# A change to a kernel

A Trainium2 kernel in raw Bass. Each change is traced through the code before it is run; then its result is given, and at the end why.

## The inputs

From the reference program:

~~~python
D_MODEL = 1024
BATCH = 1
SEQ = 512
DEPTH = 1
EPS = 1e-6
D_FF = 4 * D_MODEL
M_HEADS = 4
M_DV = D_MODEL // 8
M_DQK = M_DV // 2
M_CONV = 5
M_CHUNK = 128
A_HEADS = 4
A_NOPE = D_MODEL // 8
A_ROPE = D_MODEL // 16
A_DV = D_MODEL // 8
A_DH = A_NOPE + A_ROPE
Q_LORA = D_MODEL // 4
KV_LORA = D_MODEL // 8
ROPE_THETA = 10000.0
Q_BLOCK = 128
M_QK_W = M_HEADS * M_DQK
M_V_W = M_HEADS * M_DV
N_GATES = 4 * M_HEADS
D_MIX = M_HEADS * M_DV + A_HEADS * A_DV
IN_WIDTHS = (M_QK_W, M_QK_W, M_V_W, M_V_W, N_GATES, Q_LORA, KV_LORA, A_ROPE)
D_IN = M_QK_W * 2 + M_V_W * 2 + N_GATES + Q_LORA + KV_LORA + A_ROPE
MIX_WIDTH = D_MODEL
RET_HEADS = 4
RET_DK = MIX_WIDTH // (2 * RET_HEADS)
RET_DV = MIX_WIDTH // (2 * RET_HEADS)
RET_WIDTH = RET_HEADS * RET_DV
RET_CHUNK = 128
DIFF_HEADS = 4
DIFF_DQK = MIX_WIDTH // (4 * DIFF_HEADS)
DIFF_DV = 2 * DIFF_DQK
DIFF_WIDTH = DIFF_HEADS * DIFF_DV
IN_COLS = sum(IN_SPLITS)
IN_OFFSETS = [int(o) for o in np.cumsum(IN_SPLITS)[:-1]]
def setup_inputs(seed=0):
    out = dict(first_inputs(seed))
    for name, value in second_inputs(seed + 1).items():
        if name != "x":
            out[name + "_2"] = value
    return out
def setup_inputs(seed=0):
    import zlib
    import numpy as np
    out = dict(_drawn_inputs(seed))
    spreads = {}
    factors = {'g_mix_norm': 3.108,
     'conv_b': 23.535,
     'g_mlstm_out': 4.918,
     'g_cq': 8.0,
     'g_ckv': 8.0,
     'g_q': 8.0,
     'g_k': 8.0,
     'norm_mix_g_2': 3.096,
     'diff_subln_g_2': 34.26,
     'norm_ffn_g_2': 22.719,
     'final_norm_g_2': 7.124,
     'g_ffn_norm': 3.625}
    for name, (base, spread) in spreads.items():
        noise = np.random.default_rng([zlib.crc32(name.encode()), seed]).standard_normal(out[name].shape)
        drawn = base * np.exp(spread * noise) if base else spread * noise
        out[name] = __import__('jax').numpy.asarray(drawn.astype(out[name].dtype))
    for name, factor in factors.items():
        out[name] = (out[name] * factor).astype(out[name].dtype)
    return out
~~~

## The kernel

This version passes the check below. Parts that the changes do not touch are left out, as marked.

~~~python
from contextlib import ExitStack
import numpy as np
import concourse.bass as bass
from concourse import mybir
F32 = mybir.dt.float32
BF16 = mybir.dt.bfloat16
U32 = mybir.dt.uint32
I32 = mybir.dt.int32
ALU = mybir.AluOpType
ACT = mybir.ActivationFunctionType
AX = mybir.AxisListType
P = 128
T = 512
NT = T // P
D = 1024
KD = D // P
EPS = 1e-6
H = 4
DQK = 64
DV = 128
NC = T // P
# ... lines 22 to 30 left out
RET_DK = 128
DIFF_D = 64
P_HEADS = 8
TOPK = 16
N_KEYS = 128
LAMBDA_INIT = 0.2
CW = 512
FF_GROUPS = D_FF // CW
EX_GROUPS = N_KEYS // 4
RING = 4
CONSTS = {}
# ... lines 42 to 52 left out
    intra = np.where(rel[None] >= 0, np.exp(gamma_log[:, None, None] * np.maximum(rel[None], 0.0)), 0.0)
# ... lines 54 to 59 left out
    at, cols = 0, []
# ... lines 61 to 65 left out
    return np.concatenate(cols, axis=1)
TABLE = constant_table()
GAMMA = [float(1.0 - 2.0 ** (-5.0 - h)) for h in range(H)]
CDEC = [g ** P for g in GAMMA]
# ... lines 70 to 76 left out
        self.eng, self.sem, self.n = eng, sem, 0
    def did(self, instruction):
        instruction.then_inc(self.sem, 1)
        self.n += 1
    def wait(self):
        self.eng.wait_ge(self.sem, self.n)
def build(nc, ins, out):
    ctx = ExitStack()
    with ctx:
        def sbuf(name, shape, dt=F32):
            return ctx.enter_context(nc.sbuf_tensor(name, shape, dt))
        def sem(name):
            return ctx.enter_context(nc.semaphore(name))
        x_sb = sbuf("x_sb", [P, NT, D])
        consts = sbuf("consts", [P, TABLE.shape[1]])
        ring = sbuf("ring", [P, RING, 4096])
        split = sbuf("split", [P, 2, 2, 4096], BF16)
        arena = sbuf("arena", [P, 20480])
# ... lines 95 to 97 left out
        u_split = sbuf("u_split", [P, 2, 4096], BF16)
        ps = ctx.enter_context(nc.psum_tensor("ps", [P, 8, 512], F32))
        def const(name, **dims):
            at, n = CONSTS[name]
            a = consts[:, at:at + n]
            return a.rearrange("p (%s) -> p %s" % (" ".join(dims), " ".join(dims)), **dims) if dims else a
        ident = const("ident")
        iota = const("iota")
        mask = [const("mask_fw"), const("mask_bw")]
        def bank(i):
            return ps[:, i, :]
        def part(base, at, *shape, dt=F32):
            n = 1
            for s in shape:
                n *= s
            words = n if dt is not BF16 else n // 2
            a = base[:, at:at + words]
            if dt is not F32:
                a = a.bitcast(dt)
            if len(shape) > 1:
                names = "abcd"[:len(shape)]
                a = a.rearrange("p (%s) -> p %s" % (" ".join(names), " ".join(names)),
                                **dict(zip(names, shape)))
            return a
        split_words = split[:, :, :, :].rearrange("p s h n -> p (s h n)").bitcast(F32)
# ... lines 123 to 125 left out
        lam_in = bcast[:, 144:400].rearrange("p (a b) -> p a b", a=4)
# ... lines 127 to 130 left out
        rstd = small[:, 64:96]
# ... lines 132 to 139 left out
        row_nmax = small[:, 224:256]
        row_sum = small[:, 256:288]
        row_inv = small[:, 288:320]
        lam = small[:, 320:328]
# ... lines 144 to 185 left out
        xT_hi = part(arena, 4096, KD, T, dt=BF16)
        xT_lo = part(arena, 6144, KD, T, dt=BF16)
# ... lines 188 to 192 left out
        rqT = part(arena, 8192, H, T)
        rkT = part(arena, 10240, H, T)
        rv = part(arena, 12288, NT, H * DV)
        rg = part(arena, 14336, NT, H * DV)
# ... lines 197 to 212 stand in the diff
        top_i = arena[:, 1024:2048].bitcast(U32).rearrange("p (t g k) -> p t g k", t=NT, g=2 * P_HEADS)
        top_f = part(arena, 2048, NT, 2 * P_HEADS, TOPK)
# ... lines 215 to 232 left out
        HB = 8
# ... lines 234 to 242 left out
        SORTED, EARLY, PRE = 6, 10, 11
        pre_rows = part(arena, 18432, 2, D)
        u_words = u_split[:, :, :].rearrange("p h n -> p (h n)")
        pre_split = u_words[:, 0:4 * D].rearrange("p (b h n) -> p b h n", b=2, h=2)
# ... lines 247 to 265 left out
        ssq_done, rstd_done = sem("ssq_done"), sem("rstd_done")
        xn_done, turned, turned_hi, turned_lo = sem("xn_done"), sem("turned"), sem("turned_hi"), sem("turned_lo")
        mm_done, mm_out = sem("mm_done"), sem("mm_out")
        w_hi, w_lo, w_used = sem("w_hi"), sem("w_lo"), sem("w_used")
# ... lines 270 to 282 left out
        att_scores, att_max, att_exp, att_turned, att_out, att_pv, att_norm = (
            sem(f"att_{n}") for n in ("scores", "max", "exp", "turned", "out", "pv", "norm"))
# ... lines 285 to 291 stand in the diff
        key_scores, key_tops, cands, picks_top, places = (
# ... lines 293 to 301 left out
        pre_hi, pre_lo = sem("pre_hi"), sem("pre_lo")
        pre_in, pre_across, pre_stored = ([sem(f"pre_{n}{b}") for b in range(2)] for n in ("in", "across", "stored"))
# ... lines 304 to 308 left out
        y2_ready = sem("y2_ready")
        ff_sq = sem("ff_sq")
        S_OUT, S_FF, S_IN2, S_OUT2, S_WQ, S_EX = 0, 2, 18, 25, 27, 31
        TURN = {"mix": 0, "latent": 8, "out": 11, "ffn": 19, "mix2": 27, "out2": 35, "peer": 43}
# ... lines 313 to 318 stand in the diff
            return 16 * rounds + 16 + (16 if j4 == 0 else 0)
        def ring_chunk(j, cols=CW):
            return ring[:, j % RING, 0:KD * cols].rearrange("p (k n) -> p k n", k=KD)
        def chunk_here(eng, j):
            eng.wait_ge(ring_in[j % RING], 16 if j < RING else arrived(j % RING, j // RING))
        def high(s2, k):
            return split[:, s2, 0, :].rearrange("p (k n) -> p k n", k=k)
        def low(s2, k):
# ... lines 327 to 353 left out
        def _(sp):
# ... lines 355 to 398 left out
            def load_ff2(g, slot):
                sp.dma_start(ring[:, slot, :], w_ff2[bass.ds(g, 1)].rearrange("g p n -> (g p) n")).then_inc(ring_in[slot], 16)
            sp.wait_ge(mm_done, 16)
            load_ff1(0, 3)
            sp.wait_ge(proj_done, NT)
            load_ff1(1, 0)
# ... lines 405 to 412 stand in the diff
            def pre_turn(n):
                b = n % 2
                if n >= 2:
                    sp.wait_ge(pre_stored[b], 16 * (n // 2))
                sp.wait_ge(pre_lo, n + 1)
                for h in range(2):
                    sp.dma_start_transpose(pre_turned[:, b, h, :, :], pre_split[:, b, h, :]).then_inc(pre_across[b], 16)
            def pre_store(n):
                b = n % 2
# ... lines 422 to 439 stand in the diff
                if m == 14:
                    load, g = load_ff2, 7
                sp.wait_ge(w_lo, m)
                load(g, m % RING)
                pre_steps(m)
# ... lines 445 to 457 stand in the diff
            def load_u(g):
# ... lines 459 to 461 left out
            def load_turned(g):
                for b in range(2):
                    sp.wait_ge(pre_stored[b], 32 * (g + 1))
                sp.dma_start(ring[:, g % RING, :].bitcast(BF16), turned_dram[g, :, :]).then_inc(ring_in[g % RING], 16)
# ... lines 466 to 475 left out
            def turn_rows(half):
# ... lines 477 to 485 stand in the diff
            for n in range(16):
                store_gates(n)
                if n == 3:
                    sp.wait_ge(ex_a, 4 * 7)
                    load_turned(10)
# ... lines 491 to 543 left out
        def _(pool):
# ... lines 545 to 554 left out
            def inverse_rms(n, width, ssq_count, at=0):
                c = slice(at, at + n)
                pool.wait_ge(ssq_done, ssq_count)
                own.did(pool.tensor_scalar(mean_eps[:, c], sumsq[:, c], 1.0 / width, EPS, ALU.mult, ALU.add))
                own.wait()
                pool.tensor_tensor(rstd[:, c], mean_eps[:, c], minus_half[:, 0:n], ALU.pow).then_inc(rstd_done, 1)
# ... lines 561 to 577 left out
            def split_low(s, s4):
                pool.wait_ge(w_hi, s + 1)
                pool.tensor_tensor(split[:, s4 % 2, 1, :], ring[:, (s4 + 5) % RING, :], split[:, s4 % 2, 0, :], ALU.subtract).then_inc(w_lo, 1)
            def pre_low(n, b):
                pool.wait_ge(pre_hi, n + 1)
                pool.tensor_tensor(pre_split[:, b, 1, :], pre_rows[:, b, :], pre_split[:, b, 0, :], ALU.subtract).then_inc(pre_lo, 1)
# ... lines 584 to 586 left out
            with pool.Fori(0, 3) as i:
                for m in range(4):
                    split_low(4 * i + 3 + m, (3 + m) % 4)
                    for b in range(2):
                        pre_low(i * 8 + (2 * m + b), b)
            for s in range(15, 19):
                split_low(s, s % 4)
# ... lines 594 to 618 stand in the diff
                four = [P, P_HEADS, TOPK, TOPK]
                pool.tensor_tensor(cand[:, t % 2, :, :, :], top_v[:, t, 0::2, :].unsqueeze(3).to_broadcast(four),
                                   top_v[:, t, 1::2, :].unsqueeze(2).to_broadcast(four), ALU.add).then_inc(cands, 1)
# ... lines 622 to 624 left out
            def v_low(s, slot, s2):
                pool.wait_ge(w_hi, s + (S_EX + 1))
                pool.tensor_tensor(split[:, s2, 1, :], ring[:, slot, :], split[:, s2, 0, :], ALU.subtract).then_inc(w_lo, 1)
# ... lines 628 to 645 left out
        def _(act):
            own = Steps(act, own_a)
            squares = Steps(act, ssq_done)
            def sum_squares(src, spare, column):
                if squares.n:
                    squares.wait()
                squares.did(act.activation(spare, src, ACT.Square, accum_out=sumsq[:, column:column + 1]))
# ... lines 653 to 718 left out
            def split_high(s, s4, rounds):
                j4 = (s4 + 5) % RING
                act.wait_ge(ring_in[j4], arrived(j4, rounds))
                act.wait_ge(w_used, s - 1)
                act.activation(split[:, s4 % 2, 0, :], ring[:, j4, :], ACT.Copy).then_inc(w_hi, 1)
# ... lines 724 to 753 left out
            def pre_highs(n2):
                for b in range(2):
                    pre_high(n2, b)
# ... lines 757 to 773 left out
            split_high(17, 1, 5)
            pre_highs(14)
            split_high(18, 2, 5)
            pre_highs(15)
            for t in range(NT):
# ... lines 779 to 822 stand in the diff
                act.wait_ge(mm_out, MM["wq"] - NT + t + 1)
                sum_squares(x_sb[:, t, :], ps[:, 6:8, :].rearrange("p a b -> p (a b)"), t)
            for b in range(4):
                act.wait_ge(keys_turned, b + 1)
                act.activation(keysT[:, 4 * b:4 * b + 4, :], bank(4 + b % 2).rearrange("p (g n) -> p g n", g=4), ACT.Copy).then_inc(keys_out, 1)
# ... lines 828 to 842 left out
            def gate_step(n):
# ... lines 844 to 846 left out
                at = HB * (n % 4)
# ... lines 848 to 927 left out
        def _(pe):
# ... lines 929 to 1098 left out
            def linear_chunk(s, done_before, feature_rows, hi=xT_hi, lo=xT_lo):
                pe.wait_ge(w_hi, s + 1)
                pe.wait_ge(w_lo, s + 1)
                wh, wl = high(s % 2, KD), low(s % 2, KD)
                for r in range(4):
                    n = done_before + r
                    pe.wait_ge(mm_out, n - 1)
                    at = slice(r * P, (r + 1) * P)
                    if feature_rows:
                        mm = three_pass(bank(2 + n % 2), lambda k: wh[:, k, at], lambda k: wl[:, k, at],
                                        lambda k: hi[:, k, :], lambda k: lo[:, k, :], KD)
                    else:
                        mm = three_pass(bank(2 + n % 2), lambda k: hi[:, k, at], lambda k: lo[:, k, at],
                                        lambda k: wh[:, k, :], lambda k: wl[:, k, :], KD)
                    mm.then_inc(mm_done, 1)
                pe.wait_ge(mm_done, done_before + 4)
                pe.sem_inc(w_used, 1)
# ... lines 1116 to 1135 left out
            def ff_down(g, par, s, s2):
# ... lines 1137 to 1140 left out
                for b in range(8):
                    t, c = divmod(b, 2)
                    rows_, cols = slice(t * P, (t + 1) * P), slice(c * 512, (c + 1) * 512)
# ... lines 1144 to 1155 left out
            ff_down(6, 0, 16, 0)
            ff_down(7, 1, 17, 1)
# ... lines 1158 to 1231 stand in the diff
            for c in range(2):
                linear_chunk(S_OUT2 + c, MM["out2"] + 4 * c, False, y2T_hi, y2T_lo)
# ... lines 1234 to 1244 left out
            def half_query(n):
# ... lines 1246 to 1250 left out
                at = slice((n % 4) * P, (n % 4 + 1) * P)
# ... lines 1252 to 1350 left out
        def _(dve):
# ... lines 1352 to 1379 left out
            R = slice(0, ROWS)
            DIR = (slice(0, H), slice(32, 32 + H))
# ... lines 1382 to 1629 left out
            def norm_rows(rstd_count):
                dve.wait_ge(rstd_done, rstd_count)
                for t in range(NT):
                    dve.tensor_scalar(xn[:, t, :], x_sb[:, t, :], rstd[:, t:t + 1], None, ALU.mult).then_inc(xn_done, 1)
# ... lines 1634 to 1646 left out
            def ff_accumulate(g):
                for b in range(8):
                    t, c = divmod(b, 2)
                    dve.wait_ge(ff_b, 8 * g + b + 1)
                    dst = x_sb[:, t, c * 512:(c + 1) * 512]
# ... lines 1652 to 1662 left out
            own.did(dve.tensor_scalar(gains[64:P, G_Y2:G_Y2 + KD], gains[64:P, G_Y2:G_Y2 + KD], 1.0 - LAMBDA_INIT, None, ALU.mult))
# ... lines 1664 to 1708 stand in the diff
                    if i >= 2:
                        dve.wait_ge(dif_turned, i - 1)
# ... lines 1711 to 1762 stand in the diff
                for g in range(groups):
                    own.did(dve.max(best(g)[:, 0:8], values(g)))
                own.wait()
                for g in range(groups):
                    own.did(dve.max_index(index(g)[:, 0:8], best(g)[:, 0:8], values(g)))
# ... lines 1768 to 1772 left out
                for g in range(groups):
                    step = dve.max_index(index(g)[:, 8:16], best(g)[:, 8:16], rest(g))
# ... lines 1775 to 1782 left out
            for t in range(NT):
                for half in range(2):
                    g0 = 4 * half
                    if t or half:
                        dve.wait_ge(picks_top, 2 * t + half)
# ... lines 1788 to 1793 stand in the diff
            own.wait()
# ... lines 1795 to 1797 left out
            dve.tensor_tensor(pick_g.rearrange("p t (h k) -> p t h k", h=P_HEADS), pick_v,
                              pick_v[:, :, :, 0:1].to_broadcast([P, NT, P_HEADS, TOPK]), ALU.subtract).then_inc(gate_in, 1)
# ... lines 1800 to 1802 left out
            for t in range(NT):
# ... lines 1804 to 1809 left out
                for match, pick in ((match0, pick_1), (match1, pick_2)):
                    step = dve.tensor_reduce(pick[:, t, :].rearrange("p (h k) -> p h k", h=P_HEADS), match, AX.X, ALU.add)
# ... lines 1812 to 1883 left out
            with dve.Fori(0, 6) as i:
                live_hidden(2 * i + 20, 2 * i + 20, 0, i * 16 + 176)
                expert_add(2 * i + 19)
                live_hidden(2 * i + 21, 2 * i + 21, 1, i * 16 + 176)
# ... lines 1888 to 1894 stand in the diff
                add_one(31, 2 * t + 1)
# ... lines 1896 to 1914 left out
~~~

## The check

Each version is built for the chip and then run in the instruction-level simulator with its race detector on. The run must end, and the outputs must be finite and agree with the reference within bounds. A version can fail by a data race, a semaphore race, a deadlock, NaN or inf, wrong values, a read of memory that it has not written, or a refusal by the build. The simulator fills memory that was never written with NaN and refuses most reads of bytes that still belong to an earlier tile.

## Change 1, to the kernel above

~~~diff
--- before.py
+++ after.py
@@ -197,16 +197,16 @@
         dqT = part(arena, 16384, H, T)
         dkT = part(arena, 0, H, T)
         dv2 = part(arena, 2048, NT, H, DV)
-        y2 = part(arena, 4096, NT, D)
-        ret_in = part(split_words, 0, 2, NC, P)
-        ret_k = part(split_words, 1024, 2, NC, P)
-        ret_q = part(split_words, 2048, 2, NC, P)
-        ret_s = part(split_words, 3072, 3, P)
-        spare_row = part(split_words, 3456, P)
+        y2 = part(u_split[:, :, :].rearrange("p h n -> p (h n)").bitcast(F32), 0, NT, D)
+        ret_in = part(arena, 0, 2, NC, P)
+        ret_k = part(arena, 1024, 2, NC, P)
+        ret_q = part(arena, 16384, 2, NC, P)
+        ret_s = part(arena, 17408, 3, P)
+        spare_row = part(arena, 17792, P)
         dif = part(arena, 18432, 2, 2, T)
-        difT = part(arena, 8192, 2, T)
-        dif_sq = part(arena, 9216, P)
-        lam_t = part(arena, 9344, 2, DIFF_D)
+        difT = part(arena, 14336, 2, T)
+        dif_sq = part(consts, 2 * P, P)
+        lam_t = part(consts, 3 * P, 2, DIFF_D)
         y2T_hi = part(arena, 10240, KD, T, dt=BF16)
         y2T_lo = part(arena, 12288, KD, T, dt=BF16)
         top_v = part(arena, 0, NT, 2 * P_HEADS, TOPK)
@@ -285,7 +285,7 @@
         ff_a, ff_relu, ff_hi, ff_lo, ff_b, ff_add = (sem(f"ff_{n}") for n in ("a", "relu", "hi", "lo", "b", "add"))
         ret_scores, ret_kturned, ret_a, ret_kd, ret_qx, ret_kv, ret_state, ret_o, ret_y = (
             sem(f"ret_{n}") for n in ("scores", "kturned", "a", "kd", "qx", "kv", "state", "o", "y"))
-        rg_silu, lam_sums, lam_exp = sem("rg_silu"), sem("lam_sums"), sem("lam_exp")
+        lam_sums, lam_exp = sem("lam_sums"), sem("lam_exp")
         dif_scores, dif_max, dif_exp, dif_probs, dif_turned, dif_out, dif_pv, dif_y = (
             sem(f"dif_{n}") for n in ("scores", "max", "exp", "probs", "turned", "out", "pv", "y"))
         keys_in, keys_turned, keys_out = sem("keys_in"), sem("keys_turned"), sem("keys_out")
@@ -313,6 +313,15 @@
         TURN_LO = {"out": 0, "ffn": 8, "mix2": 16, "out2": 24, "peer": 32}
         MM = {"z": 0, "out": 16, "in2": 24, "out2": 52, "wq": 60}
         Z_ORDER = (0, 3, 1, 2)
+        IN2_ORDER = (4, 5, 6, 0, 1, 2, 3)
+        SOON = 17
+        LATE_LOADS = (19, 20, 21)
+        LATE_PAIRS = ((20,), (21,), ())
+        def in2_place(c, r):
+            return (dqT[:, r, :], dkT[:, r, :], dv2[:, r, :, :].rearrange("p h v -> p (h v)"),
+                    rqT[:, r, :], rkT[:, r, :], rv[:, r, :], rg[:, r, :])[c]
+        def dif_share(i):
+            return 12 + 276 * i // (H * NT)
         def z_width(c):
             return CW if c < 3 else TAIL
         def arrived(j4, rounds):
@@ -405,8 +414,6 @@
             peer_u = ins["peer_u_2"][0].rearrange("(p j) d -> p (j d)", p=P)
             peer_v = ins["peer_v_2"][0].rearrange("(p j) d -> p (j d)", p=P)
             def pre_load(n):
-                if n >= 4 * PRE:
-                    return
                 if n >= 2:
                     sp.wait_ge(pre_lo, n - 1)
                 sp.dma_start(pre_rows[:, n % 2, :], peer_u[:, n * D:(n + 1) * D]).then_inc(pre_in[n % 2], 16)
@@ -422,18 +429,19 @@
                 sp.wait_ge(pre_across[b], 32 * (n // 2) + 32)
                 sp.dma_start(turned_dram[n // 4, :, n % 4 * 2 * D:(n % 4 + 1) * 2 * D],
                              pre_turned[:, b, :, :, :].rearrange("p h k e -> p (h k e)")).then_inc(pre_stored[b], 16)
+            def pre_pair(p, more):
+                for n in (2 * p, 2 * p + 1):
+                    pre_turn(n)
+                    if more:
+                        pre_load(n + 2)
+                pre_store(2 * p)
+                pre_store(2 * p + 1)
             def pre_steps(m):
                 if m == 3:
                     pre_load(0)
                     pre_load(1)
-                if 4 <= m < 4 + 2 * PRE:
-                    n = 2 * (m - 4)
-                    pre_turn(n)
-                    pre_load(n + 2)
-                    pre_turn(n + 1)
-                    pre_load(n + 3)
-                    pre_store(n)
-                    pre_store(n + 1)
+                if 4 <= m < 4 + SOON:
+                    pre_pair(m - 4, m < 3 + SOON)
             for m in range(1, 15):
                 i, r = divmod(m - 1, 4)
                 load, g = ((load_ff2, 2 * i), (load_ff1, 2 * i + 2), (load_ff2, 2 * i + 1), (load_ff1, 2 * i + 3))[r]
@@ -445,13 +453,13 @@
             w_in_2 = ins["w_in_2"][0].rearrange("(p k) n -> p k n", k=KD)
             w_out_2 = ins["w_out_2"][0].rearrange("(p k) n -> p k n", k=KD)
             peer_wq = ins["peer_wq_2"][0].rearrange("(k p) n -> p k n", k=KD)
-            later = [(w_in_2, c) for c in range(7)] + [(w_out_2, c) for c in range(2)] + [(peer_wq, c) for c in range(4)]
+            later = [(w_in_2, c) for c in IN2_ORDER] + [(w_out_2, c) for c in range(2)] + [(peer_wq, c) for c in range(4)]
             for s, (w, c) in enumerate(later, S_IN2):
                 sp.wait_ge(w_lo, s - 3)
                 sp.dma_start(ring_chunk(s + 5), w[:, :, c * CW:(c + 1) * CW]).then_inc(ring_in[(s + 5) % RING], 16)
                 pre_steps(s - 3)
                 if s == 28:
-                    sp.wait_ge(y2_ready, NT * H)
+                    sp.wait_ge(y2_ready, 2 * NT * H)
                     sp.dma_start(keys, ins["peer_subkeys_2"][0].rearrange("h a n d -> n (h a) d")).then_inc(keys_in, 16)
             def load_rows(table, g, slot):
                 sp.dma_start(ring[:, slot, :], table[:, bass.ds(g * (4 * D), 4 * D)]).then_inc(ring_in[slot], 16)
@@ -477,9 +485,17 @@
                 for h in range(2):
                     sp.dma_start_transpose(turned_u[:, h, 2 * half:2 * half + 2, :, :].rearrange("p j k e -> p (j k) e"),
                                            u_split[:, h, half * 2 * D:(half + 1) * 2 * D]).then_inc(u_across[half], 16)
-            for g in range(RING):
-                sp.wait_ge(w_lo, 28 + g)
-                load_turned(g)
+            sp.wait_ge(dif_turned, H * NT)
+            pre_load(2 * SOON)
+            pre_load(2 * SOON + 1)
+            for p in range(SOON, 2 * PRE):
+                pre_pair(p, p < 2 * PRE - 1)
+                if p in LATE_LOADS:
+                    g = LATE_LOADS.index(p)
+                    sp.wait_ge(w_lo, 28 + g)
+                    load_turned(g)
+            sp.wait_ge(w_lo, 31)
+            load_turned(3)
             for g in range(RING, EARLY):
                 sp.wait_ge(ex_a, 4 * (g - RING) + 4)
                 load_turned(g)
@@ -594,25 +610,53 @@
                 for b in range(2):
                     pre_low(2 * (s - 3) + b, b)
             inverse_rms(NT, D, 36)
-            for s in range(19, 25):
-                split_low(s, s % 4)
-                for b in range(2):
-                    pre_low(2 * (s - 3) + b, b)
-            split_low(25, 1)
-            pool.wait_ge(w_used, 25)
-            pool.wait_ge(mm_out, MM["out2"])
-            for h in range(H):
+            split_low(19, 3)
+            for b in range(2):
+                pre_low(2 * (SOON - 1) + b, b)
+            split_low(20, 0)
+            split_low(21, 1)
+            def split_low_quarters(s):
+                pool.wait_ge(w_hi, s + 1)
+                for q in range(4):
+                    cols = slice(q * 1024, (q + 1) * 1024)
+                    low_done = pool.tensor_tensor(split[:, s % 2, 1, cols], ring[:, (s + 5) % RING, cols], split[:, s % 2, 0, cols], ALU.subtract)
+                low_done.then_inc(w_lo, 1)
+            def decayed_queries(h):
                 if h >= 2:
                     pool.wait_ge(ret_o, h - 1)
                 pool.tensor_tensor(ret_q[:, h % 2, :, :], rqT[:, h, :].rearrange("p (c i) -> p c i", c=NC),
                                    const("cross", h=H, i=P)[:, h, :].unsqueeze(1).to_broadcast([P, NC, P]), ALU.mult).then_inc(ret_qx, 1)
-            inverse_rms(NT * H, RET_DK, 52)
+            for s in (22, 23, 24):
+                split_low_quarters(s)
+            pool.wait_ge(mm_out, MM["in2"] + 16)
+            pool.wait_ge(dif_scores, 2 * H * NT)
+            decayed_queries(0)
+            decayed_queries(1)
+            split_low_quarters(25)
+            inverse_rms(NT * H, DV, 52, 16)
+            decayed_queries(2)
+            inverse_rms(NT, RET_DK, 56, 0)
+            decayed_queries(3)
+            for h in range(1, H):
+                inverse_rms(NT, RET_DK, 56 + 4 * h, h * NT)
             split_low(26, 2)
-            inverse_rms(NT * H, DV, 68, 16)
+            def pre_late(p):
+                for b in range(2):
+                    n = 2 * p + b
+                    pool.wait_ge(pre_in[b], 16 * p + 16)
+                    pool.wait_ge(pre_across[b], 32 * p)
+                    pool.tensor_copy(pre_split[:, b, 0, :], pre_rows[:, b, :]).then_inc(pre_hi, 1)
+                    pre_low(n, b)
+            pool.wait_ge(turned, TURN["out2"] + KD)
+            pre_late(SOON)
             split_low(27, 3)
+            pre_late(SOON + 1)
             inverse_rms(NT, D, 72)
+            pre_late(SOON + 2)
             for s in range(28, 31):
                 split_low(s, s % 4)
+                for p in LATE_PAIRS[s - 28]:
+                    pre_late(p)
             def sums(t):
                 if t >= 2:
                     pool.wait_ge(picks_top, 2 * t - 2)
@@ -779,44 +823,60 @@
                 act.wait_ge(ff_add, 8 * (FF_GROUPS - 1) + 2 * t + 4)
                 sum_squares(x_sb[:, t, :], ps[:, 6:8, :].rearrange("p a b -> p (a b)"), t)
             turned_high("mix2", G_MIX2)
-            for s in range(19, 26):
-                split_high(s, s % 4, (s + 5) // 4)
-                if s < 25:
-                    pre_highs(s - 3)
-            kdec = const("kdec")
-            for i in range(H + 1):
-                if i < H:
-                    act.wait_ge(ret_kturned, i + 1)
-                    if i >= 2:
-                        act.wait_ge(ret_kv, i - 1)
-                    act.activation(ret_k[:, i % 2, :, :], bank(1).rearrange("p (c d) -> p c d", c=NC), ACT.Copy, scale=kdec[:, i:i + 1]).then_inc(ret_kd, 1)
-                if i == 0:
-                    act.activation(rg, rg, ACT.Silu).then_inc(rg_silu, 1)
-                if i >= 1:
-                    h = i - 1
-                    act.wait_ge(ret_y, h + 1)
-                    for t in range(NT):
-                        sum_squares(y2[:, t, h * DV:(h + 1) * DV], spare_row, t * H + h)
+            split_high(19, 3, 6)
+            pre_highs(SOON - 1)
             act.wait_ge(lam_sums, 1)
             act.activation(lam[:, 2:4], lam[:, 0:2], ACT.Exp).then_inc(lam_exp, 1)
-            for i in range(H * NT + 1):
-                if i < H * NT:
-                    n_keys = (i % NT + 1) * P
-                    for m in range(2):
-                        act.wait_ge(dif_max, 2 * i + m + 1)
-                        act.activation(dif[:, i % 2, m, 0:n_keys], dif[:, i % 2, m, 0:n_keys], ACT.Exp, bias=row_nmax[:, 2 * i + m:2 * i + m + 1],
-                                       accum_out=row_sum[:, 2 * i + m:2 * i + m + 1]).then_inc(dif_exp, 1)
-                if i == 4:
-                    split_high(26, 2, 7)
-                if i >= 3:
-                    n = i - 3
-                    h, q = divmod(n, NT)
-                    act.wait_ge(dif_y, n + 1)
-                    sum_squares(y2[:, q, 512 + h * DV:512 + (h + 1) * DV], dif_sq, 16 + q * H + h)
-            for n in (14, 15):
+            split_high(20, 0, 6)
+            split_high(21, 1, 6)
+            def in2_out(n):
+                act.wait_ge(mm_done, MM["in2"] + n + 1)
+                act.activation(in2_place(*divmod(n, 4)), bank(2 + n % 2), ACT.Silu if n >= 24 else ACT.Copy).then_inc(mm_out, 1)
+            def dif_squares(n):
                 h, q = divmod(n, NT)
                 act.wait_ge(dif_y, n + 1)
-                sum_squares(y2[:, q, 512 + h * DV:512 + (h + 1) * DV], dif_sq, 16 + q * H + h)
+                sum_squares(y2[:, q, 512 + h * DV:512 + (h + 1) * DV], dif_sq, 16 + n)
+            for i in range(H * NT):
+                n_keys = (i % NT + 1) * P
+                for m in range(2):
+                    act.wait_ge(dif_max, 2 * i + m + 1)
+                    act.activation(dif[:, i % 2, m, 0:n_keys], dif[:, i % 2, m, 0:n_keys], ACT.Exp, bias=row_nmax[:, 2 * i + m:2 * i + m + 1],
+                                   accum_out=row_sum[:, 2 * i + m:2 * i + m + 1]).then_inc(dif_exp, 1)
+                if i == 0:
+                    act.wait_ge(mm_out, MM["in2"] + 12)
+                    split_high(22, 2, 6)
+                if i == 6:
+                    split_high(23, 3, 7)
+                if i == 11:
+                    split_high(24, 0, 7)
+                for n in range(12):
+                    if dif_share(i) <= 24 * n + 23 < dif_share(i + 1):
+                        in2_out(12 + n)
+                if i >= 3:
+                    dif_squares(i - 3)
+            kdec = const("kdec")
+            def decayed_keys(i):
+                act.wait_ge(ret_kturned, i + 1)
+                if i >= 2:
+                    act.wait_ge(ret_kv, i - 1)
+                act.activation(ret_k[:, i % 2, :, :], bank(1).rearrange("p (c d) -> p c d", c=NC), ACT.Copy, scale=kdec[:, i:i + 1]).then_inc(ret_kd, 1)
+            def ret_squares(h):
+                act.wait_ge(ret_y, h + 1)
+                for t in range(NT):
+                    sum_squares(y2[:, t, h * DV:(h + 1) * DV], spare_row, h * NT + t)
+            decayed_keys(0)
+            dif_squares(13)
+            split_high(25, 1, 7)
+            dif_squares(14)
+            dif_squares(15)
+            act.wait_ge(dif_pv, H * NT)
+            in2_out(24)
+            for i in range(1, H):
+                decayed_keys(i)
+                in2_out(24 + i)
+                ret_squares(i - 1)
+            ret_squares(H - 1)
+            split_high(26, 2, 7)
             turned_high("out2", G_Y2, y2T_hi)
             split_high(27, 3, 8)
             for t in range(NT):
@@ -1158,74 +1218,118 @@
             pe.wait_ge(xn_done, 3 * NT)
             turn_features("mix2", xn)
             pe.wait_ge(turned_lo, TURN_LO["mix2"] + KD)
-            for c in range(7):
-                linear_chunk(S_IN2 + c, MM["in2"] + 4 * c, c in (0, 1, 4, 5))
-            pe.wait_ge(mm_out, MM["out2"])
-            for i in range(H + 1):
-                if i < H:
-                    if i >= 1:
-                        pe.wait_ge(ret_a, i)
-                        pe.wait_ge(ret_kd, i)
-                    for c in range(NC):
-                        mm = pe.matmul(bank(0)[:, c * P:(c + 1) * P], rkT[:, i, c * P:(c + 1) * P], rqT[:, i, c * P:(c + 1) * P], start=True, stop=True)
-                    mm.then_inc(ret_scores, 1)
-                    for c in range(NC):
-                        mm = pe.transpose(bank(1)[:, c * P:(c + 1) * P], rkT[:, i, c * P:(c + 1) * P], ident)
-                    mm.then_inc(ret_kturned, 1)
-                if i >= 1:
-                    h = i - 1
-                    pe.wait_ge(ret_a, h + 1)
-                    pe.wait_ge(ret_qx, h + 1)
-                    pe.wait_ge(ret_state, h + 1)
-                    if h >= 1:
-                        pe.wait_ge(ret_y, h)
-                    for c in range(NC):
-                        dst = bank(5)[:, c * P:(c + 1) * P]
-                        mm = pe.matmul(dst, ret_in[:, h % 2, c, :], rv[:, c, h * DV:(h + 1) * DV], start=True, stop=c == 0)
-                        if c >= 1:
-                            mm = pe.matmul(dst, ret_q[:, h % 2, c, :], ret_s[:, c - 1, :], start=False, stop=True)
-                    mm.then_inc(ret_o, 1)
-                if i < H:
-                    pe.wait_ge(ret_kd, i + 1)
-                    if i >= 1:
-                        pe.wait_ge(ret_state, i)
-                    for c in range(NC - 1):
-                        mm = pe.matmul(bank(4)[:, c * P:(c + 1) * P], ret_k[:, i % 2, c, :], rv[:, c, i * DV:(i + 1) * DV], start=True, stop=True)
-                    mm.then_inc(ret_kv, 1)
+            for c in range(3):
+                linear_chunk(S_IN2 + c, MM["in2"] + 4 * c, c < 2)
+            def in2_matmuls(first, last):
+                for m in range(first, last):
+                    n, step = divmod(m, 24)
+                    c, r = divmod(n, 4)
+                    s = S_IN2 + 3 + c
+                    if step == 0:
+                        if r == 0:
+                            pe.wait_ge(w_hi, s + 1)
+                            pe.wait_ge(w_lo, s + 1)
+                        pe.wait_ge(mm_out, MM["in2"] + 11 + n)
+                    p, k = divmod(step, KD)
+                    at = slice(r * P, (r + 1) * P)
+                    w, x = (high, low, high)[p](s % 2, KD), (xT_hi, xT_hi, xT_lo)[p]
+                    if c < 2:
+                        mm = pe.matmul(bank(2 + n % 2), w[:, k, at], x[:, k, :], start=step == 0, stop=step == 23)
+                    else:
+                        mm = pe.matmul(bank(2 + n % 2), x[:, k, at], w[:, k, :], start=step == 0, stop=step == 23)
+                    if step == 23:
+                        mm.then_inc(mm_done, 1)
+                    if step == 4 and r == 0 and c >= 1:
+                        pe.wait_ge(mm_done, MM["in2"] + 12 + n)
+                        pe.sem_inc(w_used, 1)
             def dif_score(i):
                 h, q = divmod(i, NT)
                 if i >= 2:
                     pe.wait_ge(dif_max, 2 * (i - 1))
                 for m in range(2):
                     at = slice(m * DIFF_D, (m + 1) * DIFF_D)
-                    pe.matmul(bank(2 * (i % 2) + m)[:, 0:(q + 1) * P], dqT[at, h, q * P:(q + 1) * P], dkT[at, h, 0:(q + 1) * P],
+                    pe.matmul(bank(4 * (i % 2) + m)[:, 0:(q + 1) * P], dqT[at, h, q * P:(q + 1) * P], dkT[at, h, 0:(q + 1) * P],
                               start=True, stop=True).then_inc(dif_scores, 1)
-            pe.wait_ge(ret_a, H)
-            pe.wait_ge(ret_kd, H)
+            def dif_turn(n):
+                pe.wait_ge(dif_probs, n + 1)
+                if n >= 1:
+                    pe.wait_ge(dif_out, n)
+                for k in range(n % NT + 1):
+                    mm = pe.transpose(bank(6)[:, k * P:(k + 1) * P], dif[:, n % 2, 0, k * P:(k + 1) * P], ident)
+                mm.then_inc(dif_turned, 1)
+            def dif_value(n):
+                h, q = divmod(n, NT)
+                pe.wait_ge(dif_out, n + 1)
+                if n >= 1:
+                    pe.wait_ge(dif_y, n)
+                for k in range(q + 1):
+                    mm = pe.matmul(bank(7)[:, 0:DV], difT[:, n % 2, k * P:(k + 1) * P], dv2[:, k, h, :], start=k == 0, stop=k == q)
+                mm.then_inc(dif_pv, 1)
+            in2_matmuls(0, dif_share(0))
+            pe.wait_ge(mm_out, MM["in2"] + 12)
             dif_score(0)
-            for i in range(H * NT + 2):
+            for i in range(H * NT):
+                at = dif_share(i)
                 if i + 1 < H * NT:
                     dif_score(i + 1)
-                if 1 <= i <= H * NT:
-                    n = i - 1
-                    q = n % NT
-                    pe.wait_ge(dif_probs, n + 1)
-                    pe.wait_ge(ret_state, H)
-                    pe.wait_ge(ret_y, H)
-                    if n >= 2:
-                        pe.wait_ge(dif_out, n - 1)
-                    for k in range(q + 1):
-                        mm = pe.transpose(bank(4 + n % 2)[:, k * P:(k + 1) * P], dif[:, n % 2, 0, k * P:(k + 1) * P], ident)
-                    mm.then_inc(dif_turned, 1)
+                in2_matmuls(at, at + 6)
+                if i >= 1:
+                    dif_turn(i - 1)
+                in2_matmuls(at + 6, at + 12)
                 if i >= 2:
-                    n = i - 2
-                    h, q = divmod(n, NT)
-                    pe.wait_ge(dif_out, n + 1)
-                    if n >= 2:
-                        pe.wait_ge(dif_y, n - 1)
-                    for k in range(q + 1):
-                        mm = pe.matmul(bank(6 + n % 2)[:, 0:DV], difT[:, n % 2, k * P:(k + 1) * P], dv2[:, k, h, :], start=k == 0, stop=k == q)
-                    mm.then_inc(dif_pv, 1)
+                    dif_value(i - 2)
+                in2_matmuls(at + 12, dif_share(i + 1))
+            def ret_score(i):
+                if i >= 1:
+                    pe.wait_ge(ret_a, i)
+                    pe.wait_ge(ret_kd, i)
+                for c in range(NC):
+                    mm = pe.matmul(bank(0)[:, c * P:(c + 1) * P], rkT[:, i, c * P:(c + 1) * P], rqT[:, i, c * P:(c + 1) * P], start=True, stop=True)
+                mm.then_inc(ret_scores, 1)
+                for c in range(NC):
+                    mm = pe.transpose(bank(1)[:, c * P:(c + 1) * P], rkT[:, i, c * P:(c + 1) * P], ident)
+                mm.then_inc(ret_kturned, 1)
+            def ret_value(h):
+                pe.wait_ge(ret_a, h + 1)
+                pe.wait_ge(ret_qx, h + 1)
+                pe.wait_ge(ret_state, h + 1)
+                if h >= 1:
+                    pe.wait_ge(ret_y, h)
+                for c in range(NC):
+                    dst = bank(5)[:, c * P:(c + 1) * P]
+                    mm = pe.matmul(dst, ret_in[:, h % 2, c, :], rv[:, c, h * DV:(h + 1) * DV], start=True, stop=c == 0)
+                    if c >= 1:
+                        mm = pe.matmul(dst, ret_q[:, h % 2, c, :], ret_s[:, c - 1, :], start=False, stop=True)
+                mm.then_inc(ret_o, 1)
+            def ret_update(i):
+                pe.wait_ge(ret_kd, i + 1)
+                if i >= 1:
+                    pe.wait_ge(ret_state, i)
+                for c in range(NC - 1):
+                    mm = pe.matmul(bank(4)[:, c * P:(c + 1) * P], ret_k[:, i % 2, c, :], rv[:, c, i * DV:(i + 1) * DV], start=True, stop=True)
+                mm.then_inc(ret_kv, 1)
+            dif_turn(H * NT - 1)
+            in2_matmuls(288, 296)
+            pe.wait_ge(mm_out, MM["in2"] + 24)
+            pe.wait_ge(dif_max, 2 * H * NT)
+            ret_score(0)
+            in2_matmuls(296, 304)
+            dif_value(H * NT - 2)
+            ret_update(0)
+            in2_matmuls(304, 312)
+            dif_value(H * NT - 1)
+            in2_matmuls(312, 320)
+            for i in range(1, H):
+                at = 320 + 64 * (i - 1) // 3
+                ret_score(i)
+                in2_matmuls(at, at + 7)
+                ret_value(i - 1)
+                in2_matmuls(at + 7, at + 14)
+                ret_update(i)
+                in2_matmuls(at + 14, 320 + 64 * i // 3)
+            pe.wait_ge(mm_done, MM["out2"])
+            pe.sem_inc(w_used, 1)
+            ret_value(H - 1)
             pe.wait_ge(y2_ready, 2 * NT * H)
             turn_features("out2", y2)
             pe.wait_ge(turned_lo, TURN_LO["out2"] + KD)
@@ -1664,45 +1768,48 @@
             own.wait()
             norm_rows(5)
             turned_low("mix2", G_MIX2)
-            for n in range(28):
-                c, r = divmod(n, 4)
+            own.did(dve.tensor_tensor(lam_t, lam_in[:, 0:4:2, :], lam_in[:, 1:4:2, :], ALU.mult))
+            own.wait()
+            dve.tensor_reduce(lam[:, 0:2], lam_t, AX.X, ALU.add).then_inc(lam_sums, 1)
+            for n in range(12):
                 dve.wait_ge(mm_done, MM["in2"] + n + 1)
-                src = bank(2 + n % 2)
-                dst = (rqT[:, r, :], rkT[:, r, :], rv[:, r, :], rg[:, r, :], dqT[:, r, :], dkT[:, r, :],
-                       dv2[:, r, :, :].rearrange("p h v -> p (h v)"))[c]
-                if c == 4:
-                    step = dve.tensor_scalar(dst, src, DIFF_D ** -0.5, None, ALU.mult)
+                src, dst = bank(2 + n % 2), in2_place(*divmod(n, 4))
+                if n < 4:
+                    dve.tensor_scalar(dst, src, DIFF_D ** -0.5, None, ALU.mult).then_inc(mm_out, 1)
                 else:
-                    step = dve.tensor_copy(dst, src)
-                step.then_inc(mm_out, 1)
-            dve.wait_ge(pre_lo, 4 * PRE)
+                    dve.tensor_copy(dst, src).then_inc(mm_out, 1)
+                if n == 3:
+                    dve.wait_ge(lam_exp, 1)
+                    own.did(dve.tensor_tensor(lam[:, 4:5], lam[:, 3:4], lam[:, 2:3], ALU.subtract))
+                    own.wait()
+                    own.did(dve.tensor_scalar(lam[:, 5:6], lam[:, 4:5], -LAMBDA_INIT, None, ALU.add))
             intra = const("intra", h=H, i=P)
-            for i in range(H + 1):
-                if i < H:
-                    dve.wait_ge(ret_scores, i + 1)
-                    if i >= 2:
-                        dve.wait_ge(ret_o, i - 1)
-                    dve.tensor_tensor(ret_in[:, i % 2, :, :], bank(0).rearrange("p (c i) -> p c i", c=NC),
-                                      intra[:, i, :].unsqueeze(1).to_broadcast([P, NC, P]), ALU.mult).then_inc(ret_a, 1)
-                if i >= 1:
-                    dve.wait_ge(ret_o, i)
-                    dve.tensor_copy(y2[:, :, (i - 1) * DV:i * DV], bank(5).rearrange("p (t v) -> p t v", t=NT)).then_inc(ret_y, 1)
-                if i < H:
-                    dve.wait_ge(ret_kv, i + 1)
-                    own.did(dve.tensor_copy(ret_s[:, 0, :], bank(4)[:, 0:P]))
-                    own.wait()
-                    own.did(dve.scalar_tensor_tensor(ret_s[:, 1, :], ret_s[:, 0, :], CDEC[i], bank(4)[:, P:2 * P], ALU.mult, ALU.add))
-                    own.wait()
-                    dve.scalar_tensor_tensor(ret_s[:, 2, :], ret_s[:, 1, :], CDEC[i], bank(4)[:, 2 * P:3 * P], ALU.mult, ALU.add).then_inc(ret_state, 1)
-            own.did(dve.tensor_tensor(lam_t, lam_in[:, 0:4:2, :], lam_in[:, 1:4:2, :], ALU.mult))
-            own.wait()
-            dve.tensor_reduce(lam[:, 0:2], lam_t, AX.X, ALU.add).then_inc(lam_sums, 1)
-            dve.wait_ge(lam_exp, 1)
-            own.did(dve.tensor_tensor(lam[:, 4:5], lam[:, 3:4], lam[:, 2:3], ALU.subtract))
-            own.wait()
-            own.did(dve.tensor_scalar(lam[:, 5:6], lam[:, 4:5], -LAMBDA_INIT, None, ALU.add))
+            def decayed_scores(i):
+                dve.wait_ge(ret_scores, i + 1)
+                if i >= 2:
+                    dve.wait_ge(ret_o, i - 1)
+                dve.tensor_tensor(ret_in[:, i % 2, :, :], bank(0).rearrange("p (c i) -> p c i", c=NC),
+                                  intra[:, i, :].unsqueeze(1).to_broadcast([P, NC, P]), ALU.mult).then_inc(ret_a, 1)
+            def ret_rows(h):
+                dve.wait_ge(ret_o, h + 1)
+                dve.tensor_copy(y2[:, :, h * DV:(h + 1) * DV], bank(5).rearrange("p (t v) -> p t v", t=NT)).then_inc(ret_y, 1)
+            def ret_states(i):
+                dve.wait_ge(ret_kv, i + 1)
+                own.did(dve.tensor_copy(ret_s[:, 0, :], bank(4)[:, 0:P]))
+                own.wait()
+                own.did(dve.scalar_tensor_tensor(ret_s[:, 1, :], ret_s[:, 0, :], CDEC[i], bank(4)[:, P:2 * P], ALU.mult, ALU.add))
+                own.wait()
+                dve.scalar_tensor_tensor(ret_s[:, 2, :], ret_s[:, 1, :], CDEC[i], bank(4)[:, 2 * P:3 * P], ALU.mult, ALU.add).then_inc(ret_state, 1)
             negdist = const("negdist")
+            dve.wait_ge(pre_lo, 2 * SOON)
+            for b in range(2):
+                dve.wait_ge(pre_stored[b], 16 * SOON)
             for i in range(H * NT + 3):
+                if i >= 3:
+                    n = i - 3
+                    h, q = divmod(n, NT)
+                    dve.wait_ge(dif_pv, n + 1)
+                    dve.tensor_copy(y2[:, q, 512 + h * DV:512 + (h + 1) * DV], bank(7)[:, 0:DV]).then_inc(dif_y, 1)
                 if i < H * NT:
                     h, q = divmod(i, NT)
                     n_keys = (q + 1) * P
@@ -1711,52 +1818,56 @@
                     for m in range(2):
                         dve.wait_ge(dif_scores, 2 * i + m + 1)
                         own.did(dve.scalar_tensor_tensor(dif[:, i % 2, m, 0:n_keys], negdist[:, T - n_keys:T], SLOPES[h],
-                                                         bank(2 * (i % 2) + m)[:, 0:n_keys], ALU.mult, ALU.add))
+                                                         bank(4 * (i % 2) + m)[:, 0:n_keys], ALU.mult, ALU.add))
                     own.wait()
                     for m in range(2):
                         own.did(dve.tensor_reduce(row_max[:, 2 * i + m:2 * i + m + 1], dif[:, i % 2, m, 0:n_keys], AX.X, ALU.max))
                     own.wait()
                     for m in range(2):
                         dve.tensor_scalar(row_nmax[:, 2 * i + m:2 * i + m + 1], row_max[:, 2 * i + m:2 * i + m + 1], -1.0, None, ALU.mult).then_inc(dif_max, 1)
+                if 2 <= i <= H * NT + 1:
+                    n = i - 2
+                    n_keys = (n % NT + 1) * P
+                    dve.wait_ge(dif_turned, n + 1)
+                    if n >= 2:
+                        dve.wait_ge(dif_pv, n - 1)
+                    dve.tensor_copy(difT[:, n % 2, 0:n_keys], bank(6)[:, 0:n_keys]).then_inc(dif_out, 1)
                 if 1 <= i <= H * NT:
                     n = i - 1
                     n_keys = (n % NT + 1) * P
                     dve.wait_ge(dif_exp, 2 * n + 2)
                     own.did(dve.reciprocal(row_inv[:, 2 * n:2 * n + 2], row_sum[:, 2 * n:2 * n + 2]))
                     own.wait()
-                    own.did(dve.tensor_tensor(row_inv[:, 2 * n + 1:2 * n + 2], row_inv[:, 2 * n + 1:2 * n + 2], lam[:, 5:6], ALU.mult))
+                    own.did(dve.tensor_scalar(row_inv[:, 2 * n + 1:2 * n + 2], row_inv[:, 2 * n + 1:2 * n + 2], lam[:, 5:6], None, ALU.mult))
                     own.did(dve.tensor_scalar(dif[:, n % 2, 0, 0:n_keys], dif[:, n % 2, 0, 0:n_keys], row_inv[:, 2 * n:2 * n + 1], None, ALU.mult))
                     own.wait()
                     dve.scalar_tensor_tensor(dif[:, n % 2, 0, 0:n_keys], dif[:, n % 2, 1, 0:n_keys], row_inv[:, 2 * n + 1:2 * n + 2],
                                              dif[:, n % 2, 0, 0:n_keys], ALU.mult, ALU.add).then_inc(dif_probs, 1)
-                if 2 <= i <= H * NT + 1:
-                    n = i - 2
-                    n_keys = (n % NT + 1) * P
-                    dve.wait_ge(dif_turned, n + 1)
-                    if n >= 2:
-                        dve.wait_ge(dif_pv, n - 1)
-                    dve.tensor_copy(difT[:, n % 2, 0:n_keys], bank(4 + n % 2)[:, 0:n_keys]).then_inc(dif_out, 1)
-                if i >= 3:
-                    n = i - 3
-                    h, q = divmod(n, NT)
-                    dve.wait_ge(dif_pv, n + 1)
-                    dve.tensor_copy(y2[:, q, 512 + h * DV:512 + (h + 1) * DV], bank(6 + n % 2)[:, 0:DV]).then_inc(dif_y, 1)
+                if i == H * NT:
+                    decayed_scores(0)
+                if i == H * NT + 1:
+                    ret_states(0)
+            for i in range(1, H):
+                decayed_scores(i)
+                ret_rows(i - 1)
+                ret_states(i)
                 if i == 2:
                     dve.wait_ge(rstd_done, 6)
-                    dve.wait_ge(rg_silu, 1)
-                    for t in range(NT):
-                        for h in range(H):
-                            v = slice(h * DV, (h + 1) * DV)
-                            dve.scalar_tensor_tensor(y2[:, t, v], y2[:, t, v], rstd[:, t * H + h:t * H + h + 1], rg[:, t, v],
-                                                     ALU.mult, ALU.mult).then_inc(y2_ready, 1)
-            dve.wait_ge(rstd_done, 7)
-            for t in range(NT):
-                for h in range(H):
-                    v = slice(512 + h * DV, 512 + (h + 1) * DV)
-                    dve.tensor_scalar(y2[:, t, v], y2[:, t, v], rstd[:, 16 + t * H + h:17 + t * H + h], None, ALU.mult).then_inc(y2_ready, 1)
+                    for h in range(H):
+                        for t in range(NT):
+                            v = slice(512 + h * DV, 512 + (h + 1) * DV)
+                            dve.tensor_scalar(y2[:, t, v], y2[:, t, v], rstd[:, 16 + h * NT + t:17 + h * NT + t], None, ALU.mult).then_inc(y2_ready, 1)
+            ret_rows(H - 1)
+            dve.wait_ge(mm_out, MM["out2"])
+            for h in range(H):
+                dve.wait_ge(rstd_done, 7 + h)
+                for t in range(NT):
+                    v = slice(h * DV, (h + 1) * DV)
+                    dve.scalar_tensor_tensor(y2[:, t, v], y2[:, t, v], rstd[:, h * NT + t:h * NT + t + 1], rg[:, t, v],
+                                             ALU.mult, ALU.mult).then_inc(y2_ready, 1)
             turned_low("out2", G_Y2, y2T_hi, y2T_lo)
             add_linear(MM["out2"])
-            norm_rows(8)
+            norm_rows(11)
             turned_low("peer", G_FFN2)
             def top16(values, best, index, rest, groups, wait_for, signal):
                 dve.wait_ge(*wait_for)
@@ -1788,6 +1899,7 @@
                     top16(lambda g: cand[:, t % 2, g0 + g, :, :].rearrange("p a b -> p (a b)"), lambda g: pick_v[:, t, g0 + g, :],
                           lambda g: pick_i[:, t, g0 + g, :], lambda g: masked[:, g, :], 4, (cands, t + 1), picks_top)
             dve.wait_ge(picks_top, 2 * NT)
+            dve.wait_ge(pre_lo, 4 * PRE)
             own.did(dve.tensor_scalar(half_i, pick_i, 4, None, ALU.logical_shift_right))
             own.wait()
             own.did(dve.tensor_copy(half_f[:, 0, :, :, :], half_i))
@@ -1888,7 +2000,7 @@
                 expert_add(2 * i + 20)
             dve.wait_ge(out_gain_in, 16)
             def final_row(t):
-                dve.wait_ge(rstd_done, 9 + t)
+                dve.wait_ge(rstd_done, 12 + t)
                 dve.scalar_tensor_tensor(out_rows[:, t, :], x_sb[:, t, :], rstd[:, t:t + 1], out_gain, ALU.mult, ALU.mult).then_inc(out_ready, 1)
             for t in range(NT):
                 add_one(31, 2 * t)
~~~

### Trace

1. Hunks in order.
 - Buffers: `y2` moves to `u_split`; `ret_in` to arena 0..1023, `ret_k` 1024..2047, `ret_q` 16384..17407, `ret_s` 17408..17791, `spare_row` 17792..17919; `difT` to 14336..15359; `dif_sq` and `lam_t` into `consts` columns 256..511.
 - Semaphores: `rg_silu` is dropped; `IN2_ORDER`, `in2_place`, `dif_share` are new.
 - SP: `pre_pair`, 17 pairs early, 5 late; the `w_in_2` chunk order changes; keys wait for 32.
 - Pool: quartered lows, `decayed_queries`, reordered `inverse_rms`, `pre_late`.
 - ACT: evacuates in2 outputs 12..27 and squares.
 - PE: in2 matmuls interleave with differential attention, banks 0, 1, 4, 5 scores, 6 turn, 7 value; retention follows.
 - DVE: matching reorder; `final_row` waits 12+t.

2. Sizes. `u_split` is 2*4096 bf16 = 4096 words and `y2` needs 4*1024 = 4096. `pre_split` is `u_words[:, 0:4096]` bf16, words 0..2047, overlapping `y2`. `dif` at 18432..20479 overlaps `pre_rows`. Both need the pre stream paused.

3. Is the stream paused when `dif` and `y2` are written? DVE waits `pre_lo` >= 34, `pre_stored[b]` >= 16*17 = 272. Seventeen pairs give 34 rows, 17 stores per buffer, 272 each. The stores follow both transposes, so `pre_split` reads are over. `pre_load` in the pair at m=20 has `more = m < 20`, false, so rows 34 and 35 are not loaded early. Loads 0..33 are consumed by `pre_lo` 34. Closed.

4. Where is m=20 issued? `pre_steps(s-3)` at s=23, after `sp.wait_ge(w_lo, 20)`. `w_lo` 20 comes with s=19. Load s=23 goes to ring slot 28%4=0, last held by s=19 (slot 24%4=0). Its low must be done: `w_lo` >= 20. Fine. Pool's last early pair is n=32, 33 after `split_low(19)`; ACT does `pre_highs(16)`. SP needs row loads 32, 33, issued in m=19 (s=22, `w_lo` 19). Pool at 19 needs chunk 19, loaded at s=19. No cycle.

5. ACT order: `split_high(19)`, `pre_highs(16)`, `lam_sums`, then highs 20, 21. DVE gives `lam_sums` before the in2 evacuations, after `turned_low`. `lam_t` writes consts 256..511. Are those columns dead? Names `ident`, `iota`, `mask_fw`, `mask_bw` are the first four fetched; masks belong to mLSTM. The table order is left out, so this rests on 2P being the masks. `dif_sq` 256..383 is written by ACT while `lam_t` is 384..511, disjoint. With ident and iota each 128 wide, the placement fits masks.

6. `split_high(s, s4, rounds)` numbers: s=19: slot 0, (24)//4=6. s=20: 25//4=6, slot 1. s=22: 27//4=6, slot 3. s=23: 28//4=7. s=24: 7. s=25: 30//4=7. s=26: 31//4=7. s=27: 8. All agree.

7. `w_used` waits: high s waits s-1. s=22 needs 21: chunks 19, 20 completed, since chunk s increments to s+1 after its use. `linear_chunk` for 18, 19, 20 (c 0..2) brings it to 21. s=22 waits 21, fine. s=23 needs 22, meaning chunk 21 done: PE increments at c=1, step 4, after `mm_done` of the previous chunk (MM+12+4 = 16 chunks). That is m = 96+4. s=24 needs 23 at m = 196; s=25 needs 24 at m = 292; s=26 needs 25, from the explicit `sem_inc` after `mm_done` >= 52.

8. Deadlock over the interleave. `dif_share(i) = 12+276i//16`: 0:12, 1:29, 2:46, 3:63, 4:81, 5:98, 6:115, 7:132, 8:150, 9:167, 10:184, 11:201, 12:219, 16:288. Chunk 22 (c=1) starts at m=96, inside i=4 (81..98), at+12 = 93 onward, after `dif_turn(3)` and `dif_value(2)`. It needs `w_hi` 23: ACT's high 22 at i=0, after `mm_out` >= MM+12 and `w_used` 21. Good. ACT at i=6 needs `w_used` 22, PE at m=100, in i=5's step (98..115). `dif_exp` for 6 comes before that wait, so does PE reach m=100 without ACT beyond i=6's exps? PE i=5 does `dif_score(6)`, which waits `dif_max` 10, then matmuls 98..104. Yes.
 Chunk 23 (c=2) starts m=192, in i=10 (184..201), third piece 196 or second 190..196. It needs high 23 at ACT i=6. Fine. ACT i=11 waits `w_used` 23, at m=196, in i=10's third piece, after `dif_turn(9)` and `dif_value(8)`. ACT exps up to 11 are done already. Fine. Chunk 24 (c=3) starts m=288, after `dif_turn(15)`, with high 24 done at i=11.

9. Quarter lows on Pool: `w_lo` increments only on the last of four. Pool has no cross-core reads, since each core owns its partitions, and consumers wait for the last instruction; the Trainium skill says completion needs all eight cores for that instruction, and cores run their shares in order, so earlier quarters are complete per core. Does the race detector accept this? In-order queue completion carries it; GpSimd is described as strict FIFO per core.

10. ACT evacuations: n completes at step 23, `dif_share(i) <= 24n+23 < dif_share(i+1)`. i=0: 12..28 includes 23, so `in2_out(12)`. PE reaches 24 of chunk n=1, waiting `mm_out` >= MM+11+1 = MM+12: matmul n needs outputs up to n-2. Right. Range over i covers 12..287, values 23..287, all 12. Is PE's `mm_done` for that trip reachable before ACT goes on? In trip i PE needs `dif_score(i+1)` (`dif_max` 2i), `dif_turn(i-1)` (`dif_probs` i, exps i-1), `dif_value(i-2)` (`dif_out` i-1, `dif_y` i-2). ACT has issued exps i by then. DVE: `dif_probs` i is in trip i, after its max for i and `dif_out` (n=i-2). `dif_turned` i-1 from PE trip i-1. No dependence on ACT beyond its trip i-1. Closed.

11. mm_out as a shared counter: DVE increments 12, ACT thereafter. ACT's `in2_out(12)` increments could mix with DVE's only if DVE's 12 were unfinished; ACT waits `mm_out` >= MM+12 first at i=0, and the exp there needs `dif_max` from DVE. PE waits too. Then `add_linear` after. Closed. Does ACT's `in2_out` carry increments for `MM["out2"]` = 52? 24+28. Yes.

12. Destinations. `in2_place`: c=3 `rqT` 8192.., c=4 `rkT` 10240.., c=5 `rv` 12288..14335, c=6 `rg` 14336..16383, overlapping `difT` 14336..15359. ACT waits `dif_pv` >= 16 before `in2_out(24)`. But PE must reach `mm_done` n=24 (m=312): the order is `dif_value(15)` after 304..312, then matmuls. n=26 (m=336) needs `mm_out` +37, n=25 output. `in2_out(24)` follows `dif_pv` 16, reached. Good. `xT` 4096..8191 stays untouched by `y2` now.

13. `ret_in` at 0..1023 and `ret_k` at 1024..2047 overlay `dkT`. The last `dkT` read is `dif_score(15)`. DVE's `decayed_scores(0)` waits `ret_scores`, behind it in PE order. ACT's `decayed_keys(0)` waits `ret_kturned`, likewise. `ret_q` overlays `dqT` 16384: Pool waits `dif_scores` 32. `ret_s` 17408 in `dqT` again: written after `ret_kv`. `spare_row` 17792: after `ret_y`. Closed.

14. PSUM. Dif scores use 0/1 and 4/5; `ret_score(0)` writes 0,1 after `dif_max` 32. `ret_update(0)` writes bank 4: last read by DVE at i=15, covered. Bank 5 the same. Bank 6: `dif_turn(n)` waits `dif_out` n. Bank 7: `dif_value(n)` waits `dif_y` n. DVE copies `dif_y` at trip top before max; `dif_value(n)` of PE trip n+2 wants `dif_y` n, done in DVE trip n+2, after `dif_pv` n. DVE trip i needs scores i, PE trip i-1. No cycle.
 `turn_features` and the ACT square output `ps[6:8]` lie at other times. in2 n=12 first uses bank 2 with `mm_out` +11.

15. `dif_max` >= 2(i-1) in `dif_score(i)`, buffers two deep: bank of i-2 read finished by `dif_max` 2(i-1). `dif[:, i%2]` overwrite waits `dif_turned` i-1. Part m=1 of that buffer was read by DVE earlier, completed through `dif_probs`. Good.

16. Rstd counts. Old: 36→5, 52→6, 68→7, 72→8. New `ssq_done`: 36, dif squares 52, ret h 56, 60, 64, 68, then 72. `inverse_rms` calls: 6 (dif), 7, 8, 9, 10, 11. `norm_rows(11)`, final 12+t. Consistent. Pool `mean_eps` slices: dif at 16..31, ret at 0..15, `minus_half[:,0:n]` fine. Column maps: `16+n` with n=h*NT+q, read `16+h*NT+t`; ret `h*NT+t` both sides.

17. Pool order risk: `split_low_quarters(25)` sits after `decayed_queries(1)`; `decayed_queries(0)` needs `mm_out` +16 (rqT, n 12..15) and `dif_scores` 32. High 25 is in ACT after `decayed_keys(0)`, which needs `ret_kturned` 1; PE gets there after `in2_out(23)`. ACT issued 23 in trip 15. Then `inverse_rms` wants 52: dif_squares(15). `decayed_queries(2)` waits `ret_o` 1, PE i=1 `ret_value(0)`. PE needs `ret_qx` 1, given. `ret_value(2)` needs `ret_qx` 3, before which Pool needs `w_hi` 26, the 52 squares and `ret_o` 1. `decayed_queries(3)` follows `inverse_rms(56)`, ret_squares(0), ACT trip i=1 after `in2_out(25)`. `ret_value(3)` wants it, fine. DVE waits `rstd_done` 6 at i=2, independent. ACT trip i=1: `decayed_keys(1)`, `in2_out(25)` (m up to 335) completes in PE trip 1 (320..341). Trip 2: `in2_out(26)` needs m=359, PE trip 2 is 341..362. Trip 3: 383, 362..384. PE's `ret_value(i-1)` needs `ret_state(i-1)`, fine; `ret_update(i)` waits `ret_kd` i+1, issued before `in2_out`. Fine.

18. Does `ret_k[0]` need `ret_a` order? `ret_score(i)` waits `ret_a` i, `ret_kd` i. Good. `dve.wait_ge(mm_out, 52)` then reads `rg`. `ret_value(0)` reads `rv`: PE waited `mm_out` +24.

19. Late pre stream. SP waits `dif_turned` 16 before `pre_load(34)` into `pre_rows` = `dif`. Does anything still read `dif`? The last transpose reads it; DVE reads finished with `dif_probs`; ACT's too. But where is that wait in SP's program: after the `later` loop, whose s=28 waits `y2_ready` 32 and s=30 `w_lo` 27. Fine. `pre_load(n)` also waits `pre_lo` 33, 34. `pre_split` writes over `y2`: Pool waits `turned` `TURN["out2"]+KD`. `y2` was read by turns, complete; ACT's squares precede. `pre_late` waits `pre_across` 32*17 = 544: two transposes of 16 each per row, 17 rows per buffer. `pre_in` 16*17+16 = 288. Right.

20. Late pair hazards. `pre_turned` region is not printed; `pre_turn` n>=2 waits `pre_stored[b]`. Its overlap with new buffers: earlier `y2`, `ret_*` used other places, and DVE's added `pre_stored` wait before the dif loop protects something early, presumably `difT`/`rg` space or `y2`. In the late phase, `pre_turned` might meet `rqT`, `y2T` or `top_v` space; the deciding line is left out. `pre_in` wait 34's `pre_turn` runs during out2/peer.

21. Late deadlock: LATE_PAIRS (20,), (21,), (): Pool does 17, 18, 19, low 28, 20, low 29, 21, low 30. SP p=19 then waits `w_lo` 28, which follows `split_low(27)`: available. p=20: before it SP issued loads 40, 41 in pair 19. Then g=1 waits `w_lo` 29, after low 28; low 28 needs its high and chunk, issued. Pool then pair 20 already. p=21: g=2 waits `w_lo` 30, after low 29. Final `w_lo` 31. `load_turned(0)` slot 0 held chunk 27 (32%4=0), `w_lo` 28. `load_turned(g)` waits `pre_stored` 32(g+1), satisfied. Consistent.

22. `keys` wait 32 with y2_ready now both halves; its place may have overlapped old memory; the wait is stronger. DVE's `pre_lo` 44·... wait `4*PRE` = 44 before `half_i` covers `dif` space reuse.

23. Legality: `tensor_scalar` with `lam[:,5:6]` pointer is fine; `lam[:,5:6]` is written with `own.did` at n=3 and first read after later `own.wait`s. ACT Silu to SBUF from PSUM is legal; the later Exp/Silu switches only cost time.

24. Weighing. Counters, banks and most overlays close on printed lines. The riskiest access is `dif` written over `pre_rows` with `y2` over `pre_split`, closed by `dve.wait_ge(pre_lo, 2 * SOON)` and the `pre_stored` waits, with `turned` and `dif_turned` on return. Residual doubt lies in unprinted `pre_turned` and the constant columns. The forecast is a pass.

Verdict before the run: it passes the check (chance of passing: 77 in 100).

### Result

The version passed the check. It also gave the right result on a Trainium2 chip.

## Why change 1 passed

A near version failed with a data race:

~~~text
PsumBankConflict: PSUM bank conflict (core 0): PE WRITE(ps) and the earlier DVE READ(ps) both use PSUM bank 7, partitions 0-31, and nothing orders them: the earlier instruction is DVE instruction #702 and engine PE is only synchronized with DVE instructions through #701.
Prior Instruction I-13977 : DVE TensorCopy wait:S[dif_pv]>=1 out=[dt.float32@u_split_set+512:[[4096, 128], [1, 128]]] in=[dt.float32@ps_set+3584:[[4096, 128], [1, 128]]]  update:S[dif_y]++1
[cut]
~~~

From that version to this one (the hunks that bear on the fault; one other is left out):

~~~diff
--- before.py
+++ after.py
@@ -1261,8 +1261,8 @@
                 h, q = divmod(n, NT)
                 pe.wait_ge(dif_out, n + 1)
-                if n >= 2:
-                    pe.wait_ge(dif_y, n - 1)
+                if n >= 1:
+                    pe.wait_ge(dif_y, n)
                 for k in range(q + 1):
-                    mm = pe.matmul(bank(7)[:, (n % 2) * DV:(n % 2 + 1) * DV], difT[:, n % 2, k * P:(k + 1) * P], dv2[:, k, h, :], start=k == 0, stop=k == q)
+                    mm = pe.matmul(bank(7)[:, 0:DV], difT[:, n % 2, k * P:(k + 1) * P], dv2[:, k, h, :], start=k == 0, stop=k == q)
                 mm.then_inc(dif_pv, 1)
             in2_matmuls(0, dif_share(0))
@@ -1806,4 +1806,9 @@
                 dve.wait_ge(pre_stored[b], 16 * SOON)
             for i in range(H * NT + 3):
+                if i >= 3:
+                    n = i - 3
+                    h, q = divmod(n, NT)
+                    dve.wait_ge(dif_pv, n + 1)
+                    dve.tensor_copy(y2[:, q, 512 + h * DV:512 + (h + 1) * DV], bank(7)[:, 0:DV]).then_inc(dif_y, 1)
                 if i < H * NT:
                     h, q = divmod(i, NT)
@@ -1832,16 +1844,4 @@
                     dve.scalar_tensor_tensor(dif[:, n % 2, 0, 0:n_keys], dif[:, n % 2, 1, 0:n_keys], row_inv[:, 2 * n + 1:2 * n + 2],
                                              dif[:, n % 2, 0, 0:n_keys], ALU.mult, ALU.add).then_inc(dif_probs, 1)
-                if 2 <= i <= H * NT + 1:
-                    n = i - 2
-                    n_keys = (n % NT + 1) * P
-                    dve.wait_ge(dif_turned, n + 1)
-                    if n >= 2:
-                        dve.wait_ge(dif_pv, n - 1)
-                    dve.tensor_copy(difT[:, n % 2, 0:n_keys], bank(6)[:, 0:n_keys]).then_inc(dif_out, 1)
-                if i >= 3:
-                    n = i - 3
-                    h, q = divmod(n, NT)
-                    dve.wait_ge(dif_pv, n + 1)
-                    dve.tensor_copy(y2[:, q, 512 + h * DV:512 + (h + 1) * DV], bank(7)[:, (n % 2) * DV:(n % 2 + 1) * DV]).then_inc(dif_y, 1)
                 if i == H * NT:
                     decayed_scores(0)
~~~

The tightest place is PSUM bank 7, which one `dif_value` fills while the DVE may still be copying out the previous product. In the passing version `dif_value(n)` waits `pe.wait_ge(dif_y, n)` for every `n >= 1`, so copies 0 to n-1 have completed before it writes `bank(7)[:, 0:DV]`.

The near version gave even and odd `n` different 128-column slices of bank 7 (columns 0 to 127 and 128 to 255) and waited only `dif_y` n-1, from n = 2. Disjoint columns do not separate banks. Its message names the DVE copy that waits `dif_pv` >= 1 and writes `u_split` at +512, which is the copy for n = 0, as #702. The PE write is likely `dif_value(1)`, which had no `dif_y` wait. Its `dif_out` wait for 2 likely ends at #701, the `difT` copy that stood just before the `dif_y` copy.

The rule comes from the message, and the Trainium skill's PSUM page agrees: two engines on one bank and quadrant collide even at disjoint columns. The new order, with the `dif_y` copy at the top of the DVE trip, lets PE's stricter wait be met early. The old order would have met it too, only later (not run).

The trace in hindsight. The forecast was right. Step 14 decided it: "`dif_value(n)` waits `dif_y` n" is the line whose weaker form raced. Step 24 nevertheless ranked `dif` over `pre_rows` as the riskiest access.

Step 12 is false at "needs `mm_out` +37, n=25 output": the matmuls from m = 336 are local n = 14, so the wait is +25, satisfied by output 24. Step 7 is false at "= 16 chunks": the sum is 16 output blocks. Step 5 is false at "`lam_t` writes consts 256..511": `lam_t` starts at column 3 * P and takes 384..511, as the same step says two sentences before its end, and 256..383 is `dif_sq`.

Steps 5, 20 and 22 rest on left-out lines: the constant columns, the place of `pre_turned`, and what `4 * PRE` protects. The pass settles those doubts for the simulator, and the separate chip run gave the right result.

To carry over. When PE and DVE share a PSUM bank through alternating column slices, require PE's wait to cover the DVE's most recent read of that bank, not the read two trips back. Check the first trip where the wait is conditional.
